# A change to a kernel

A Trainium2 kernel in raw Bass for eight cores. Each change is traced through the code before it is run; then its result is given, and at the end why.

## The inputs

From the reference program:

~~~python
D_MODEL = 1024
BATCH = 1
SEQ = 512
DEPTH = 1
CHUNK = 64
Q_BLOCK = 128
DSA_WIDTH = D_MODEL // 2
DSA_HEAD_DIM = 64
DSA_HEADS = DSA_WIDTH // DSA_HEAD_DIM
IDX_HEADS = 8
IDX_DIM = 64
TOPK_MAX = 256
HG_WIDTH = D_MODEL - DSA_WIDTH
HG_DK = 128
HG_HEADS = HG_WIDTH // HG_DK
HG_DV = HG_WIDTH // HG_HEADS
D_FF = ((8 * D_MODEL // 3 + 255) // 256) * 256
ALPHA = (2.0 * DEPTH) ** 0.25
BETA = (8.0 * DEPTH) ** -0.25
LN_EPS = 1e-5
RMS_EPS = 1e-6
SPLIT_SIZES = (DSA_WIDTH, DSA_WIDTH, DSA_WIDTH, IDX_HEADS * IDX_DIM, IDX_DIM, IDX_HEADS,
               HG_HEADS * HG_DK, HG_HEADS * HG_DK, HG_WIDTH, HG_WIDTH)
D_PROJ = sum(SPLIT_SIZES)
kernel_name = "hybrid_dsa_hgrn2_deepnorm_block"
_drawn_inputs = setup_inputs
def setup_inputs(seed: int = 0) -> dict:
    key = jax.random.key(seed)
    keys = jax.random.split(key, 16)
    f32 = jnp.float32
    x = jax.random.normal(keys[0], (BATCH, SEQ, D_MODEL), f32)
    col_scale = []
    for j, s in enumerate(SPLIT_SIZES):
        col_scale.append(jnp.full((s,), BETA if j in (2, 8) else 1.0, f32))
    col_scale = jnp.concatenate(col_scale)
    w_in = jax.random.normal(keys[1], (DEPTH, D_MODEL, D_PROJ), f32) * (D_MODEL ** -0.5) * col_scale
    w_out = jax.random.normal(keys[2], (DEPTH, D_MODEL, D_MODEL), f32) * (D_MODEL ** -0.5) * BETA
    hg_lb_logits = 0.1 * jax.random.normal(keys[3], (DEPTH + 1, HG_HEADS * HG_DK), f32)
    hg_norm_g = 1.0 + 0.02 * jax.random.normal(keys[4], (DEPTH, HG_WIDTH), f32)
    ln1_g = 1.0 + 0.02 * jax.random.normal(keys[5], (DEPTH, D_MODEL), f32)
    ln1_b = 0.02 * jax.random.normal(keys[6], (DEPTH, D_MODEL), f32)
    w_gate = jax.random.normal(keys[7], (DEPTH, D_MODEL, D_FF), f32) * (D_MODEL ** -0.5) * BETA
    w_up = jax.random.normal(keys[8], (DEPTH, D_MODEL, D_FF), f32) * (D_MODEL ** -0.5) * BETA
    w_down = jax.random.normal(keys[9], (DEPTH, D_FF, D_MODEL), f32) * (D_FF ** -0.5) * BETA
    ln2_g = 1.0 + 0.02 * jax.random.normal(keys[10], (DEPTH, D_MODEL), f32)
    ln2_b = 0.02 * jax.random.normal(keys[11], (DEPTH, D_MODEL), f32)
    return {"x": x, "w_in": w_in, "w_out": w_out, "hg_lb_logits": hg_lb_logits,
            "hg_norm_g": hg_norm_g, "ln1_g": ln1_g, "ln1_b": ln1_b, "w_gate": w_gate,
            "w_up": w_up, "w_down": w_down, "ln2_g": ln2_g, "ln2_b": ln2_b}
def setup_inputs(seed=0):
    import zlib
    import numpy as np
    out = dict(_drawn_inputs(seed))
    spreads = {}
    factors = {'hg_lb_logits': 3.249,
     'hg_norm_g': 8.0,
     'ln1_g': 2.694,
     'ln1_b': 2.732,
     'ln2_g': 2.921,
     'ln2_b': 2.83}
    for name, (base, spread) in spreads.items():
        noise = np.random.default_rng([zlib.crc32(name.encode()), seed]).standard_normal(out[name].shape)
        drawn = base * np.exp(spread * noise) if base else spread * noise
        out[name] = __import__('jax').numpy.asarray(drawn.astype(out[name].dtype))
    for name, factor in factors.items():
        out[name] = (out[name] * factor).astype(out[name].dtype)
    return out
~~~

## The kernel

This version passes the check below. Parts that the changes do not touch are left out, as marked.

~~~python
from contextlib import ExitStack
import concourse.bass as bass
from concourse import mybir
F32 = mybir.dt.float32
F32R = mybir.dt.float32r
I32 = mybir.dt.int32
ALU = mybir.AluOpType
ACT = mybir.ActivationFunctionType
CORES = 8
P = 128
SEQ, D = 512, 1024
OWN = SEQ // CORES
PRIOR = SEQ - OWN
TILES = SEQ // P
KT = D // P
HEADS, DH = 8, 64
PAIRS = HEADS // 2
TOPK = 128
HG = 4
CH = 64
PRIOR_CHUNKS = PRIOR // CH
# ... lines 22 to 25 left out
IDX_SCALE = (64 ** -0.5) * (8 ** -0.5)
# ... lines 27 to 29 left out
LEVELS = [32, 16, 8, 4, 2, 1]
NL = len(LEVELS)
# ... lines 32 to 34 left out
OWN_COLUMNS = ((1536, 2120), (0, 3656))
OUT_TILES = [4, 5, 6, 7, 0, 1, 2, 3]
# ... lines 37 to 44 stand in the diff
         + [("value", 3144, 0), ("value", 3144, 1)]
         + [("in", "dv", 1280, 256)]
         + [("out", i) for i in range(KT // 2)]
         + [("ffn", c, i) for c in range(len(CHUNKS)) for i in range(KT // ffn_tiles(c))]
# ... lines 49 to 54 stand in the diff
OUT0 = SLABS.index(("out", 0))
DOWN0 = SLABS.index(("down", 0))
# ... lines 57 to 63 stand in the diff
    if SLABS[m][:3] == ("in", "dk", 768):
        FREED.append((RING, DECAYED))
    if SLABS[m][:3] == ("in", "dv", 1024):
# ... lines 67 to 69 left out
    if SLABS[m][:3] == ("in", "dv", 1280):
        FREED += [(RING + 4 + i, m) for i in range(4)]
PLACES = RING + 8
# ... lines 73 to 82 stand in the diff
X1T_BANK = (7, 4, 2, 3)
AT_BANK = [2 * (h // 4) + h % 2 for h in range(HEADS)]
# ... lines 85 to 113 left out
def array_of(n):
    def name(m):
        kind = SLABS[m][0]
        return "ik" if SLABS[m][1] == "ik" else "in" if kind in ("own", "value") else kind
    return name(n), sum(1 for m in range(n) if name(m) == name(n))
def build(nc, xT, x_own, absent, columns, ln1_g, ln1_b, ln2_g, ln2_b, slabs, out):
    with ExitStack() as ctx:
        def sem(name):
            return ctx.enter_context(nc.semaphore(name))
        top = [16512]
        def at(name, shape, dt, offset):
            return nc.alloc_sbuf_tensor_at(name, shape, dt, offset=offset)
# ... lines 126 to 134 left out
        ident = keep("ident", [P, P])
        level_mask = keep("level_mask", [P, NL, CH // 2], I32)
        dist = keep("dist", [P, SEQ])
        gone = keep("gone", [P, SEQ])
# ... lines 139 to 146 left out
        iw2 = keep("iw2", [P, PAIRS])
# ... lines 148 to 151 left out
        chunk_sum = keep("chunk_sum", [P, HG, PRIOR_CHUNKS])
# ... lines 153 to 159 left out
        xT_hi = keep("xT_hi", [P, KT, SEQ], F32R)
        xT_lo = keep("xT_lo", [P, KT, SEQ], F32R)
        raw_at = top[0]
        ring = keep("ring", [P, RING, 2048])
# ... lines 164 to 169 stand in the diff
        kkT = keep("kkT", [P, HG, SEQ])
        G_at = top[0]
        GT = keep("GT", [P, HG, SEQ])
        yT_at = top[0]
# ... lines 174 to 181 left out
        ik2_at = top[0]
        ik2 = keep("ik2", [P, SEQ])
        score_at = top[0]
        score = keep("score", [P, SEQ])
        hq_at = top[0]
        hqT = keep("hqT", [P, HG, OWN])
        kk_own = keep("kk_own", [P, HG, OWN])
        G_own = keep("G_own", [P, HG, OWN])
        qgT = keep("qgT", [P, HG, OWN])
        AT_at = top[0]
        AT = keep("AT", [P, TILES, HG, OWN])
        AT_lo = at("AT_lo", [P, TILES, HG * OWN], F32R, AT_at)
        AT_hi = at("AT_hi", [P, TILES, HG * OWN], F32R, ik2_at)
        o_rms = keep("o_rms", [P, 2])
        hgT = keep("hgT", [P, HG, OWN])
        aT = keep("aT", [P, PAIRS, OWN])
        x_raw = at("x_raw", [P, KT, SEQ], F32, kk_at)
        keep_state = at("keep_state", [P, SEQ], F32, bm_at)
# ... lines 200 to 205 stand in the diff
        ik_hi = at("ik_hi", [P, SEQ], F32R, bm_at + 4096)
        iq_parts = at("iq_parts", [P, PAIRS, 2, OWN], F32R, bm_at + 6144)
        iq_hi = at("iq_hi", [P, PAIRS, OWN], F32R, score_at)
        own_n = at("own_n", [P, 512], F32, bm_at + 2048)
        x1 = at("x1", [P, 512], F32, hq_at + 2048)
# ... lines 211 to 220 left out
        ps = ctx.enter_context(nc.psum_tensor("ps", [P, 8, 512], F32))
        x_loaded = [sem(f"x_loaded{i}") for i in range(len(FIRST))]
        slab_loaded = [sem(f"slab_loaded{s}") for s in range(PLACES)]
        first_loaded = [sem(f"first_loaded{i}") for i in range(len(FIRST))]
# ... lines 225 to 230 stand in the diff
        unit_done, unit_out = sem("unit_done"), sem("unit_out")
        own_copied, own_ps, own_out = sem("own_copied"), sem("own_ps"), sem("own_out")
        iw_ready, ik_ready = sem("iw_ready"), sem("ik_ready")
        ik_hi_done, ik_lo_done, iq_step = sem("ik_hi_done"), sem("ik_lo_done"), sem("iq_step")
        idx_done, rel_done, acc_done, acc_shifted = (sem(s) for s in ("idx_done", "rel_done", "acc_done", "acc_shifted"))
        topk_step, mask_ready, mask_spread, bias_ready = (
            sem(s) for s in ("topk_step", "mask_ready", "mask_spread", "bias_ready"))
        lb_step, lb_exp = sem("lb_step"), sem("lb_exp")
        f_done, kk_done, ln_done, G_done = sem("f_done"), sem("kk_done"), sem("ln_done"), sem("G_done")
        suffix, own_kept, R_done, R_exp, kd_mul = (sem(s) for s in ("suffix", "own_kept", "R_done", "R_exp", "kd_mul"))
        prior_ps, prior_out = sem("prior_ps"), sem("prior_out")
        lev_sub, lev_exp, lev_mul, lev_ps, A_step = (
            sem(s) for s in ("lev_sub", "lev_exp", "lev_mul", "lev_ps", "A_step"))
        qg_exp, qg_mul = sem("qg_exp"), sem("qg_mul")
        A_hi_done, A_lo_done = sem("A_hi_done"), sem("A_lo_done")
# ... lines 246 to 253 left out
        stats_done, stats_spread = sem("stats_done"), sem("stats_spread")
        x1T_ps, x1T_act, x1T_dve, x1_step = sem("x1T_ps"), sem("x1T_act"), sem("x1T_dve"), sem("x1_step")
        silu_done, h_done, h_ps, hT_out = (sem(s) for s in ("silu_done", "h_done", "h_ps", "hT_out"))
        last_step, stored = sem("last_step"), sem("stored")
        block = ctx.enter_context(nc.Block())
        def raw(n):
            s = slot_of(n)
            return ring[:, s, :] if s < RING else more[s - RING][:]
# ... lines 262 to 276 stand in the diff
        @block.sync
        def _(sp):
            def load(n):
                before = FREED[n][1]
                if before == DECAYED:
                    sp.wait_ge(kd_mul, 1)
                elif before == LOGITS:
                    sp.wait_ge(qk_done, 2)
                elif before == TURNED:
                    sp.wait_ge(pT_done, PAIRS)
                elif before is not None:
                    wait_used(sp, before)
# ... lines 289 to 300 stand in the diff
            sp.dma_start(gone[0:OWN, :], absent.partition_broadcast(OWN).rearrange("p a s -> p (a s)")
                         ).then_inc(gone_loaded, 16)
            for n in range(OWN_SLABS[KT // 2], own_rows[0]):
                load(n)
            sp.wait_ge(lev_ps, 1)
            sp.dma_start(x1[:], x_own).then_inc(res_loaded, 16)
            for n in range(own_rows[0], parameters[0]):
                load(n)
            sp.wait_ge(unit_done, OF_KIND["y"][3] + 1)
            for t, v in ((g1, ln1_g), (b1, ln1_b), (g2, ln2_g), (b2, ln2_b)):
                for half in range(2):
                    sp.dma_start(t[OWN * half:OWN * (half + 1), :],
                                 v[:, 512 * half:512 * (half + 1)].partition_broadcast(OWN).rearrange("p a d -> p (a d)")
                                 ).then_inc(par_loaded, 16)
            for n in range(parameters[0], NS):
                load(n)
            sp.wait_ge(last_step, 2)
            sp.dma_start(out[:, 0:256], x1[:, 0:256]).then_inc(stored, 16)
            sp.wait_ge(stored, 32)
        @block.tensor
        def _(pe):
            mm, turn = nc.tensor.matmul, nc.tensor.transpose
            def three(o, a_hi, a_lo, b_hi, b_lo, first, end):
                mm(o, a_hi, b_hi, start=first, stop=False)
                mm(o, a_hi, b_lo, start=False, stop=False)
                return mm(o, a_lo, b_hi, start=False, stop=end)
            def keep_warm(count):
                for _ in range(count):
# ... lines 329 to 343 stand in the diff
                if kind == "y":
                    pe.wait_ge(A_lo_done, 1)
                    for part in range(2):
                        for i in range(TILES):
                            c = slice(i * 512 + (2 * u + part) * P, i * 512 + (2 * u + part + 1) * P)
                            last = three(ps[:, j % 2, 256 * part:256 * part + 256], hi[:, c], lo[:, c],
# ... lines 350 to 358 stand in the diff
                        for kt in range(KT):
                            c = slice(kt * 256, kt * 256 + 256)
                            last = three(ps[:, j % 2, 256 * part:256 * part + 256], xT_hi[:, kt, i * P:(i + 1) * P],
                                         xT_lo[:, kt, i * P:(i + 1) * P], hi[:, c], lo[:, c], kt == 0, kt == KT - 1)
                else:
                    for kt in tiles:
                        c = slice((2 * kt + u) * P, (2 * kt + u + 1) * P)
                        last = three(ps[:, j % 2, :], hi[:, c], lo[:, c], xT_hi[:, kt, :], xT_lo[:, kt, :],
                                     kt == 0, kt == KT - 1)
                if KT - 1 in tiles:
# ... lines 369 to 389 stand in the diff
                    for half in range(2):
                        last = mm(ps[OWN * half:OWN * (half + 1), o_bank, 0:cols], stationary,
                                  raw(n)[:, (2 * kk + half) * cols:(2 * kk + half + 1) * cols],
                                  start=first and kk == 0, stop=end and kk == len(rows) - 1)
                last.then_inc(slab_used, 1)
            def own_products(p, parts=range(KT // 2)):
# ... lines 396 to 401 stand in the diff
            def own_turned(p):
                pe.wait_ge(own_copied, p + 1)
                if p:
                    pe.wait_ge(own_out, HQ + 1)
                for g in range(4):
                    last = turn(ps[:, 3, g * P:(g + 1) * P], own_n[:, g * P:(g + 1) * P], ident[:])
                last.then_inc(own_ps, 1)
            def four_heads(keys, h0, done):
                for h in range(h0, h0 + 4):
                    a, b = DH * (h % 2), OWN * AT_HALF[h]
                    last = mm(ps[b:b + OWN, 4 + AT_BANK[h], :], own_q[a:a + DH, h // 2, :], keys(a, h // 2),
# ... lines 413 to 433 left out
            def levels():
# ... lines 435 to 439 left out
                for l, m in enumerate(LEVELS):
                    bank, c = (6, 256 + 128 * l) if l < 2 else (7, 128 * (l - 2))
                    for h in range(HG):
                        X = E[:, l, h, :]
# ... lines 444 to 473 left out
            def turn_p(g):
# ... lines 475 to 477 left out
                for j in range(TILES):
                    last = turn(ps[:, 2 + g % 2, j * P:(j + 1) * P], probs[:, g, j * P:(j + 1) * P], ident[:])
                last.then_inc(pT_done, 1)
            def weighted_values(g):
                pe.wait_ge(pT_out, 2 * (g // 2) + 2)
                bank = 4 if g < 2 else 7
                pe.wait_ge(masked, 1 if g < 2 else PAIRS)
                pe.wait_ge(unit_out, OF_KIND["dv"][1 if g < 2 else 3] + 1)
                for j in range(TILES):
                    for h in (2 * g, 2 * g + 1):
                        b, q = OWN * (h % 2), OWN * AT_HALF[h]
                        last = mm(ps[b:b + OWN, bank, (g % 2) * OWN:(g % 2 + 1) * OWN], vN[:, j, h * DH:(h + 1) * DH],
                                  pT[:, AT_BANK[h], j, q:q + OWN], start=(j == 0), stop=(j == TILES - 1))
                last.then_inc(pv_done, 1)
            def mix(i):
# ... lines 493 to 496 left out
                    pe.wait_ge(aT_out, i - 1)
                beside(MIX_BANK, OUT0 + i, 512, [(hgT if i < 2 else aT)[:, kt % 4, :] for kt in OUT_TILES[2 * i:2 * i + 2]],
# ... lines 499 to 516 stand in the diff
            unit(dk[3])
            unit(dv[0])
# ... lines 519 to 555 left out
            def turn_hidden(c):
# ... lines 557 to 559 left out
                for b in range(CHUNKS[c][1] // P):
                    last = turn(ps[:, 4 + c % 2, OWN * b:OWN * (b + 1)], h_n[OWN:P, c % 2, b * P:(b + 1) * P],
# ... lines 562 to 573 left out
        def _(act):
            def cp(o, i, scale=1.0):
                return nc.scalar.activation(o, i, ACT.Copy, scale=scale)
# ... lines 577 to 609 stand in the diff
                    c = 256 * (g // 2)
                    if g == 0:
                        act.wait_ge(mask_ready, 1)
                    cp(vN[:, 2 * u:2 * u + 2, c:c + 256], src.rearrange("p (i f) -> p i f", i=2)).then_inc(unit_out, 1)
                else:
                    cp(yT[:, 2 * g:2 * g + 2, :], src.rearrange("p (i f) -> p i f", i=2)).then_inc(unit_out, 1)
# ... lines 616 to 622 left out
            def to_heads(p, scale):
# ... lines 624 to 626 left out
                cp(own_q[:], turned_of(p), scale).then_inc(own_out, 1)
            def exps(g):
                act.wait_ge(masked, g + 1)
                nc.scalar.activation(probs[:, g, :], probs[:, g, :], ACT.Exp, bias=nmax[:, g:g + 1], scale=-1.0,
                                     accum_out=rsum[:, g:g + 1]).then_inc(exp_done, 1)
# ... lines 632 to 653 stand in the diff
                    act.wait_ge(acc_done, g - 1)
# ... lines 655 to 667 stand in the diff
            nc.scalar.activation(qgT[:], G_own[:], ACT.Exp).then_inc(qg_exp, 1)
            own_copy(1)
            act.wait_ge(lev_sub, 2 * NL)
            nc.scalar.activation(E[:], E[:], ACT.Exp).then_inc(lev_exp, 1)
            out_of(dk[2])
# ... lines 673 to 682 stand in the diff
            cp(AT[0:OWN, 3, :, :].rearrange("p h t -> p (h t)"), ps[0:OWN, 5, 256:512]).then_inc(prior_out, 1)
            act.wait_ge(prior_out, 1)
# ... lines 685 to 698 stand in the diff
            turned_p(1)
            wait_used(act, VALUE0 + 1)
            for g in range(2):
                last = nc.scalar.activation(o_sq[:, g, :], ps[:, 6, g * P:(g + 1) * P], ACT.Square,
                                            accum_out=o_rms[:, g:g + 1])
            last.then_inc(sq_done, 1)
# ... lines 705 to 754 left out
            act.dma_start(out[:, 256:512], x1[:, 256:512]).then_inc(stored, 16)
        @block.vector
        def _(dve):
# ... lines 758 to 766 stand in the diff
                                ).then_inc(lo_done, 1)
            V.memset(eps_ln[:], LN_EPS)
            V.memset(eps_rms[:], RMS_EPS)
# ... lines 770 to 784 stand in the diff
            V.tensor_tensor(lb_e[:], lb_l, lb_m[:].unsqueeze(1).broadcast_to([P, 2, HG]), ALU.subtract).then_inc(lb_step, 1)
            dve.wait_ge(lb_exp, 1)
            V.tensor_tensor(lb_m[:], lb_e[:, 0, :], lb_e[:, 1, :], ALU.add).then_inc(lb_step, 1)
            dve.wait_ge(lb_step, 3)
            V.reciprocal(lb_m[:], lb_m[:]).then_inc(lb_step, 1)
            dve.wait_ge(lb_step, 4)
# ... lines 791 to 803 stand in the diff
            dve.wait_ge(iq_step, 1)
            for odd in range(2):
                rows = slice(OWN * odd, OWN * (odd + 1))
# ... lines 807 to 813 stand in the diff
                if g == 0:
                    ins = V.tensor_scalar(acc[:], rel[:, 0, :], iw2[:, 0:1], None, ALU.mult)
                else:
                    dve.wait_ge(acc_done, g)
                    ins = V.scalar_tensor_tensor(out=acc[:], in0=rel[:, g % 2, :], scalar=iw2[:, g:g + 1], in1=acc[:],
                                                 op0=ALU.mult, op1=ALU.add)
                ins.then_inc(acc_done, 1)
            dve.wait_ge(acc_shifted, 1)
            dve.wait_ge(consts_ready, 1)
            V.tensor_tensor(score[0:OWN, :], acc[0:OWN, :], half_sum[0:OWN, :], ALU.add).then_inc(topk_step, 1)
            dve.wait_ge(topk_step, 1)
            dve.wait_ge(gone_loaded, 16)
            V.scalar_tensor_tensor(out=score[0:OWN, :], in0=gone[0:OWN, :], scalar=NEG, in1=score[0:OWN, :],
# ... lines 827 to 832 stand in the diff
                    dve.wait_ge(topk_step, t + 2)
                    if t % 2 == 0:
                        V.max(out=top8[0:OWN, :], in_=score[0:OWN, :]).then_inc(topk_step, 1)
                    else:
# ... lines 837 to 889 stand in the diff
                V.tensor_tensor_reduce(out=probs[:, g, :], in0=ps[:, 4 + g, :], in1=probs[:, g, :], scale=-1.0,
                                       scalar=3.0e38, op0=ALU.add, op1=ALU.min, accum_out=nmax[:, g:g + 1]
                                       ).then_inc(masked, 1)
            for g in range(PAIRS):
                dve.wait_ge(exp_done, g + 1)
# ... lines 895 to 901 stand in the diff
                                ).then_inc(o_normed, 1)
            dve.wait_ge(o_turned, 1)
            dve.wait_ge(hg_scaled, HG)
            V.tensor_tensor(hgT[:].rearrange("p h t -> p (h t)"), ps[:, 6, 256:512],
                            hgT[:].rearrange("p h t -> p (h t)"), ALU.mult).then_inc(r_step, 1)
            def residual(s):
                wait_used(dve, (OUT0 + KT // 2, NS)[s] - 1)
# ... lines 909 to 953 left out
        def _(pool):
# ... lines 955 to 974 left out
            g.tensor_tensor(xo[:], xT_hi[:, :, PRIOR:SEQ].bitcast(F32), xT_lo[:, :, PRIOR:SEQ].bitcast(F32), ALU.add
                            ).then_inc(xo_ready, 1)
            then(g.iota(dist[:], pattern=[[-1, SEQ]], base=PRIOR, channel_multiplier=1,
                        allow_small_or_imprecise_dtypes=True))
            then(g.tensor_scalar(dist[OWN:P, :], dist[OWN:P, :], -float(OWN), None, ALU.add))
            then(g.tensor_scalar(score[:], dist[:], 0.0, None, ALU.max))
            then(g.tensor_scalar(dist[:], dist[:], -1.0, 0.0, ALU.mult, ALU.max))
# ... lines 982 to 988 stand in the diff
                g.tensor_scalar(kkT[:, h, :], GT[:, h, :], -1.0, 1.0, ALU.mult, ALU.add).then_inc(kk_done, 1)
            G4 = GT[:].rearrange("p h (c t) -> p h c t", t=CH)
            pool.wait_ge(suffix, PRIOR_CHUNKS)
            pool.wait_ge(own_kept, 2)
            for h in range(HG):
# ... lines 994 to 999 stand in the diff
                ref = G1[:, :, m - 1:m].broadcast_to([P, HG * CH // (2 * m), m])
                g.tensor_tensor(e1, ref, G1, ALU.subtract).then_inc(lev_sub, 1)
                g.tensor_tensor(e2, G2, ref, ALU.subtract).then_inc(lev_sub, 1)
            pool.wait_ge(R_exp, 1)
            g.tensor_tensor(kkT[:, :, 0:PRIOR], GT[:, :, 0:PRIOR], kkT[:, :, 0:PRIOR], ALU.mult).then_inc(kd_mul, 1)
# ... lines 1005 to 1031 left out
    shared.update((k, np.ascontiguousarray(v)) for k, v in rows.items())
# ... lines 1033 to 1039 left out
        own = tokens[OWN * c:OWN * (c + 1)]
# ... lines 1041 to 1051 left out
~~~

## The check

Each version is built for the chip and then run in the instruction-level simulator with its race detector on. The run must end, and the outputs must be finite and agree with the reference within bounds. A version can fail by a data race, a semaphore race, a deadlock, NaN or inf, wrong values, a read of memory that it has not written, or a refusal by the build. The simulator fills memory that was never written with NaN and refuses most reads of bytes that still belong to an earlier tile.

## Change 1, to the kernel above

~~~diff
--- before.py
+++ after.py
@@ -37,8 +37,8 @@
 FFN_TILES = [0, 1, 4, 5, 2, 3, 6, 7]
 def ffn_tiles(c):
     return 2 * 512 // CHUNKS[c][1]
-SLABS = ([("in", "hf", 2632, 256), ("in", "ik", 2048, 72)]
-         + [("own", 0, 0), ("own", 0, 1), ("in", "hf", 2888, 256), ("own", 0, 2), ("own", 0, 3)]
+SLABS = ([("value", 2632, 0), ("value", 2632, 1), ("in", "ik", 2048, 72)]
+         + [("own", 0, i) for i in range(KT // 2)]
          + [("in", "dk", 512, 256)]
          + [("own", 1, i) for i in range(KT // 2)]
          + [("in", "dk", 768, 256), ("in", "dv", 1024, 256), ("x", "y", 0, 256), ("x", "y", 1, 256)]
@@ -49,6 +49,7 @@
          + [("down", q) for q in range(FT // 2)])
 NS = len(SLABS)
 NDOWN = FT // 2
+HF_SLABS = [0, 1]
 SPLIT = [n for n, s in enumerate(SLABS) if s[0] in ("in", "x")]
 OWN_SLABS = [n for n, s in enumerate(SLABS) if s[0] == "own"]
 VALUE0 = SLABS.index(("value", 3144, 0))
@@ -57,7 +58,7 @@
 FFN_SLABS = [[n for n, s in enumerate(SLABS) if s[:2] == ("ffn", c)] for c in range(len(CHUNKS))]
 RING = 11
 DECAYED, LOGITS, TURNED = "decayed", "logits", "turned"
-USED = sorted(range(NS), key=lambda n: n + 2.5 * (n == SPLIT[2]))
+USED = list(range(NS))
 FREED = [(s, None) for s in range(RING)]
 for m in USED:
     FREED.append((FREED[m][0], m))
@@ -73,10 +74,11 @@
 def slot_of(n):
     return FREED[n][0]
 def loaded(n):
-    return 16 * sum(1 for m in range(1, n + 1) if slot_of(m) == slot_of(n))
+    return 16 * sum(1 for m in range(len(HF_SLABS), n + 1) if slot_of(m) == slot_of(n))
 UNITS = [(k, u, SLABS[n][1]) for k, n in enumerate(SPLIT) for u in range(2 if SLABS[n][3] == 256 else 1)]
 OF_KIND = {kind: [j for j, v in enumerate(UNITS) if v[2] == kind] for _, _, kind in UNITS}
 NU = len(UNITS)
+IK_BANK, IW_BANK = 4, 5
 MIX_BANK, DOWN_BANK = 5, 6
 FIRST = [(0, 1), (1, 2), (2, 4), (4, 6), (6, 8)]
 PIECE_OF = [i for i, (a, b) in enumerate(FIRST) for _ in range(a, b)]
@@ -164,6 +166,7 @@
         ring_lo = at("ring_lo", [P, RING, 2048], F32R, raw_at)
         w_hi_at = top[0]
         w_hi = keep("w_hi", [P, 2, 2048], F32R)
+        w_hi_flat = w_hi[:].rearrange("p k c -> p (k c)")
         xo_at = top[0]
         xo = keep("xo", [P, KT, OWN])
         kk_at = top[0]
@@ -200,6 +203,7 @@
         rel = at("rel", [P, 2, SEQ], F32, v_at)
         acc = at("acc", [P, SEQ], F32, v_at + 4096)
         half_sum = at("half_sum", [P, SEQ], F32, v_at + 6144)
+        ik_w = at("ik_w", [P, KT * P], F32R, yT_at)
         E = at("E", [P, NL, HG, OWN], F32, yT_at)
         pT = at("pT", [P, PAIRS, TILES, P], F32, kk_at)
         ik_lo = at("ik_lo", [P, SEQ], F32R, ik2_at)
@@ -225,6 +229,7 @@
         first_hi, first_lo = sem("first_hi"), sem("first_lo")
         small_loaded, gone_loaded, res_loaded, par_loaded = (
             sem(s) for s in ("small_loaded", "gone_loaded", "res_loaded", "par_loaded"))
+        hf_done, hf_out, iw_done = sem("hf_done"), sem("hf_out"), sem("iw_done")
         hi_done, lo_done, slab_used = sem("hi_done"), sem("lo_done"), sem("slab_used")
         const_step, ident_ready, consts_ready = sem("const_step"), sem("ident_ready"), sem("consts_ready")
         xT_hi_done, xT_lo_done, xo_ready = (sem(s) for s in ("xT_hi_done", "xT_lo_done", "xo_ready"))
@@ -262,15 +267,21 @@
         def wait_slab(eng, n):
             eng.wait_ge(slab_loaded[slot_of(n)], loaded(n))
         def wait_used(eng, n):
-            if n in SPLIT:
+            if n in HF_SLABS:
+                eng.wait_ge(hf_done, HG)
+            elif n == SPLIT[0]:
+                eng.wait_ge(iw_done, 1)
+            elif n in SPLIT:
                 eng.wait_ge(unit_done, sum(1 for k, _, _ in UNITS if SPLIT[k] <= n))
             else:
-                eng.wait_ge(slab_used, sum(1 for m in range(n + 1) if m not in SPLIT))
+                eng.wait_ge(slab_used, sum(1 for m in range(n + 1) if m not in SPLIT and m not in HF_SLABS))
         def ik_raw(n):
             return raw(n)[:, 0:KT * 72].rearrange("p (k c) -> p k c", c=72)[:, :, 0:DH]
         def ik_parts(w):
-            v = w[:, 0:KT * P].rearrange("p (k c) -> p k c", c=P)
+            v = w.rearrange("p (k c) -> p k c", c=P)
             return v[:, :, 0:DH], v[:, :, DH:P]
+        def unit_bank(j):
+            return IK_BANK if UNITS[j][2] == "ik" else j % 2
         def blocks(t, m):
             v = t.rearrange("p h (b t) -> p (h b) t", t=2 * m)
             return v[:, :, 0:m], v[:, :, m:2 * m]
@@ -289,12 +300,12 @@
                 name, row = array_of(n)
                 size = slabs[name].shape[2]
                 sp.dma_start(raw(n)[:, 0:size], slabs[name][row]).then_inc(slab_loaded[slot_of(n)], 16)
-            first = slabs[array_of(0)[0]][0]
+            name, row = array_of(0)
             for i, (a, b) in enumerate(FIRST):
-                sp.dma_start(raw(0)[:, 256 * a:256 * b], first[:, 256 * a:256 * b]).then_inc(first_loaded[i], 16)
+                c = slice(512 * (a % 4), 512 * (a % 4 + b - a))
+                sp.dma_start(raw(a // 4)[:, c], slabs[name][row + a // 4][:, c]).then_inc(first_loaded[i], 16)
                 sp.dma_start(x_raw[:, a:b, :], xT[:, a:b, :]).then_inc(x_loaded[i], 16)
             sp.dma_start(small_t[:], columns).then_inc(small_loaded, 16)
-            load(1)
             own_rows, parameters = ([n for n, f in enumerate(FREED[:NS]) if f[1] == e] for e in (LOGITS, VALUE0 + 1))
             for n in range(2, OWN_SLABS[KT // 2]):
                 load(n)
@@ -329,15 +340,10 @@
                     mm(ps[:, 1, 0:P], ident[:], ident[:], start=True, stop=True)
             def unit(j, tiles=range(KT)):
                 k, u, kind = UNITS[j]
-                n = SPLIT[k]
-                s = slot_of(n)
-                if kind == "ik":
-                    wait_slab(pe, n)
-                    pe.wait_ge(xo_ready, 1)
-                    for kt in range(KT):
-                        mm(ps[0:OWN, 4, 0:8], xo[:, kt, :], raw(n)[:, kt * 72 + DH:kt * 72 + 72],
-                           start=kt == 0, stop=kt == KT - 1)
-                pe.wait_ge(lo_done, k)
+                s = slot_of(SPLIT[k])
+                pe.wait_ge(lo_done, k + 1)
+                if kind == "dk":
+                    pe.wait_ge(hf_out, HG)
                 if j >= 2:
                     pe.wait_ge(unit_out, j - 1)
                 hi, lo = w_hi[:, k % 2, :], ring_lo[:, s, :]
@@ -350,9 +356,9 @@
                                          AT_hi[:, i, :], AT_lo[:, i, :], i == 0, i == TILES - 1)
                 elif kind == "ik":
                     for kt in range(KT):
-                        both = hi[:, kt * P:(kt + 1) * P]
-                        mm(ps[:, j % 2, :], both, xT_hi[:, kt, :], start=kt == 0, stop=False)
-                        last = mm(ps[:, j % 2, :], both, xT_lo[:, kt, :], start=False, stop=kt == KT - 1)
+                        both = ik_w[:, kt * P:(kt + 1) * P]
+                        mm(ps[:, IK_BANK, :], both, xT_hi[:, kt, :], start=kt == 0, stop=False)
+                        last = mm(ps[:, IK_BANK, :], both, xT_lo[:, kt, :], start=False, stop=kt == KT - 1)
                 elif kind == "dv":
                     for part in range(2):
                         i = 2 * u + part
@@ -369,21 +375,30 @@
                     last.then_inc(unit_done, 1)
             def first_units():
                 for kt in range(KT):
-                    for u in range(2):
-                        c = slice((2 * kt + u) * P, (2 * kt + u + 1) * P)
-                        if u == 0:
-                            pe.wait_ge(first_hi, PIECE_OF[kt] + 1)
-                            pe.wait_ge(xT_hi_done, kt + 1)
-                        mm(ps[:, u, :], w_hi[:, 0, c], xT_hi[:, kt, :], start=kt == 0, stop=False)
-                    for u in range(2):
-                        c = slice((2 * kt + u) * P, (2 * kt + u + 1) * P)
-                        if u == 0:
-                            pe.wait_ge(first_lo, PIECE_OF[kt] + 1)
-                            pe.wait_ge(xT_lo_done, kt + 1)
-                        mm(ps[:, u, :], ring_lo[:, 0, c], xT_hi[:, kt, :], start=False, stop=False)
-                        last = mm(ps[:, u, :], w_hi[:, 0, c], xT_lo[:, kt, :], start=False, stop=kt == KT - 1)
+                    c = [slice(512 * kt + P * h, 512 * kt + P * (h + 1)) for h in range(HG)]
+                    low = ring_lo[:, kt // 4, :]
+                    cl = [slice(512 * (kt % 4) + P * h, 512 * (kt % 4) + P * (h + 1)) for h in range(HG)]
+                    pe.wait_ge(first_hi, PIECE_OF[kt] + 1)
+                    pe.wait_ge(xT_hi_done, kt + 1)
+                    if kt < KT - 1:
+                        for h in range(HG):
+                            mm(ps[:, h, :], w_hi_flat[:, c[h]], xT_hi[:, kt, :], start=kt == 0, stop=False)
+                    pe.wait_ge(first_lo, PIECE_OF[kt] + 1)
+                    pe.wait_ge(xT_lo_done, kt + 1)
+                    for h in range(HG):
                         if kt == KT - 1:
-                            last.then_inc(unit_done, 1)
+                            mm(ps[:, h, :], w_hi_flat[:, c[h]], xT_hi[:, kt, :], start=False, stop=False)
+                        mm(ps[:, h, :], low[:, cl[h]], xT_hi[:, kt, :], start=False, stop=False)
+                        last = mm(ps[:, h, :], w_hi_flat[:, c[h]], xT_lo[:, kt, :], start=False, stop=kt == KT - 1)
+                        if kt == KT - 1:
+                            last.then_inc(hf_done, 1)
+            def index_weights():
+                wait_slab(pe, SPLIT[0])
+                pe.wait_ge(xo_ready, 1)
+                for kt in range(KT):
+                    last = mm(ps[0:OWN, IW_BANK, 0:8], xo[:, kt, :], raw(SPLIT[0])[:, kt * 72 + DH:kt * 72 + 72],
+                              start=kt == 0, stop=kt == KT - 1)
+                last.then_inc(iw_done, 1)
             def beside(o_bank, n, cols, rows, first, end):
                 wait_slab(pe, n)
                 for kk, stationary in enumerate(rows):
@@ -396,6 +411,8 @@
                 pe.wait_ge(xo_ready, 1)
                 if p:
                     pe.wait_ge(own_copied, p)
+                else:
+                    pe.wait_ge(hf_out, HG)
                 for i in parts:
                     beside(2, OWN_SLABS[p * KT // 2 + i], 512, [xo[:, kt, :] for kt in (2 * i, 2 * i + 1)],
                            i == 0, i == KT // 2 - 1)
@@ -499,18 +516,15 @@
                        i == 0, i == KT // 2 - 1)
             pe.wait_ge(ident_ready, 1)
             keep_warm(7)
-            hf, dk, dv, y = (OF_KIND[kind] for kind in ("hf", "dk", "dv", "y"))
+            dk, dv, y = (OF_KIND[kind] for kind in ("dk", "dv", "y"))
             first_units()
             unit(OF_KIND["ik"][0])
-            own_products(0, range(0, 3))
-            unit(hf[2], range(0, 4))
-            own_products(0, range(3, 4))
-            unit(hf[2], range(4, KT))
+            index_weights()
+            own_products(0)
+            unit(dk[0])
             own_turned(0)
-            unit(hf[3])
+            unit(dk[1])
             index()
-            unit(dk[0])
-            unit(dk[1])
             own_products(1)
             unit(dk[2])
             own_turned(1)
@@ -577,33 +591,33 @@
             def split_hi(k):
                 n = SPLIT[k]
                 wait_slab(act, n)
-                if k >= 2:
+                if k >= 3:
                     wait_used(act, SPLIT[k - 2])
+                elif k:
+                    act.wait_ge(hf_done, HG)
                 if SLABS[n][1] == "ik":
-                    ins = cp(ik_parts(w_hi[:, k % 2, :])[0], ik_raw(n))
+                    ins = cp(ik_parts(ik_w[:])[0], ik_raw(n))
                 else:
                     ins = cp(w_hi[:, k % 2, :], raw(n))
                 ins.then_inc(hi_done, 1)
             for i, (a, b) in enumerate(FIRST):
-                cols = slice(256 * a, 256 * b)
+                cols = slice(512 * (a % 4), 512 * (a % 4 + b - a))
                 act.wait_ge(first_loaded[i], 16)
-                cp(w_hi[:, 0, cols], raw(0)[:, cols]).then_inc(first_hi, 1)
+                cp(w_hi[:, a // 4, cols], raw(a // 4)[:, cols]).then_inc(first_hi, 1)
                 act.wait_ge(x_loaded[i], 16)
                 for kt in range(a, b):
                     cp(xT_hi[:, kt, :], x_raw[:, kt, :]).then_inc(xT_hi_done, 1)
-            split_hi(1)
+            split_hi(0)
             act.wait_ge(lb_step, 2)
             nc.scalar.activation(lb_e[:], lb_e[:], ACT.Exp).then_inc(lb_exp, 1)
             def out_of(j):
                 k, u, kind = UNITS[j]
                 act.wait_ge(unit_done, j + 1)
                 g = OF_KIND[kind].index(j)
-                src = ps[:, j % 2, :]
+                src = ps[:, unit_bank(j), :]
                 if kind == "ik":
-                    cp(ik2[0:OWN, :], ps[0:OWN, j % 2, :])
-                    cp(half_sum[0:OWN, :], ps[OWN:P, j % 2, :]).then_inc(unit_out, 1)
-                elif kind == "hf":
-                    nc.scalar.activation(kkT[:, g, :], src, ACT.Sigmoid).then_inc(unit_out, 1)
+                    cp(ik2[0:OWN, :], src[0:OWN, :])
+                    cp(half_sum[0:OWN, :], src[OWN:P, :]).then_inc(unit_out, 1)
                 elif kind == "dk":
                     cp(kT[:, g, :], src).then_inc(unit_out, 1)
                 elif kind == "dv":
@@ -632,22 +646,27 @@
             def turned_p(g):
                 act.wait_ge(pT_done, g + 1)
                 cp(pT[:, g, :, :].rearrange("p j q -> p (j q)"), ps[:, 2 + g % 2, :]).then_inc(pT_out, 1)
-            hf, dk, dv, y = (OF_KIND[kind] for kind in ("hf", "dk", "dv", "y"))
-            out_of(hf[0])
-            out_of(hf[1])
-            split_hi(2)
+            dk, dv, y = (OF_KIND[kind] for kind in ("dk", "dv", "y"))
+            for h in range(HG):
+                act.wait_ge(hf_done, h + 1)
+                nc.scalar.activation(kkT[:, h, :], ps[:, h, :], ACT.Sigmoid).then_inc(hf_out, 1)
             out_of(OF_KIND["ik"][0])
+            act.wait_ge(iw_done, 1)
             for half in range(2):
-                last = cp(iw2[OWN * half:OWN * (half + 1), :], ps[0:OWN, 4, half:8:2], IDX_SCALE)
+                last = cp(iw2[OWN * half:OWN * (half + 1), :], ps[0:OWN, IW_BANK, half:8:2], IDX_SCALE)
             last.then_inc(iw_ready, 1)
             act.wait_ge(ik_ready, 2)
             cp(ik_hi[:], ik2[:]).then_inc(ik_hi_done, 1)
+            split_hi(1)
+            for h in range(HG):
+                act.wait_ge(kk_done, h + 1)
+                nc.scalar.activation(GT[:, h, :], GT[:, h, :], ACT.Ln).then_inc(ln_done, 1)
             own_copy(0)
-            out_of(hf[2])
+            out_of(dk[0])
             to_heads(IQ, 1.0)
             cp(hqT[:], turned_of(HQ)).then_inc(own_out, 1)
-            split_hi(3)
-            out_of(hf[3])
+            split_hi(2)
+            out_of(dk[1])
             for g in range(PAIRS):
                 act.wait_ge(idx_done, g + 1)
                 if g >= 2:
@@ -655,13 +674,7 @@
                 nc.scalar.activation(rel[:, g % 2, :], ps[:, 4 + g, :], ACT.Relu).then_inc(rel_done, 1)
             act.wait_ge(acc_done, PAIRS)
             cp(half_sum[0:OWN, :], acc[OWN:P, :]).then_inc(acc_shifted, 1)
-            split_hi(4)
-            for h in range(HG):
-                act.wait_ge(kk_done, h + 1)
-                nc.scalar.activation(GT[:, h, :], GT[:, h, :], ACT.Ln).then_inc(ln_done, 1)
-            out_of(dk[0])
-            out_of(dk[1])
-            split_hi(5)
+            split_hi(3)
             act.wait_ge(R_done, HG)
             nc.scalar.activation(GT[:, :, 0:PRIOR], GT[:, :, 0:PRIOR], ACT.Exp).then_inc(R_exp, 1)
             act.wait_ge(own_kept, 2)
@@ -673,10 +686,8 @@
             to_heads(DQ, DH ** -0.5)
             nc.scalar.activation(hgT[:], turned_of(HGATE), ACT.Silu).then_inc(own_out, 1)
             out_of(dk[3])
-            split_hi(6)
+            split_hi(4)
             out_of(dv[0])
-            act.wait_ge(mask_ready, 2)
-            cp(gone[OWN:P, :], gone[0:OWN, :]).then_inc(mask_spread, 1)
             act.wait_ge(prior_ps, 1)
             cp(AT[:, 0:2, :, :].rearrange("p i h t -> p (i h t)"), ps[:, 4, :])
             cp(AT[:, 2, :, :].rearrange("p h t -> p (h t)"), ps[:, 5, 0:256])
@@ -685,14 +696,16 @@
             act.wait_ge(A_step, 1 + NL)
             cp(AT_hi[:], AT[:].rearrange("p i h t -> p i (h t)")).then_inc(A_hi_done, 1)
             out_of(dv[1])
-            split_hi(7)
+            split_hi(5)
+            act.wait_ge(mask_ready, 2)
+            cp(gone[OWN:P, :], gone[0:OWN, :]).then_inc(mask_spread, 1)
             out_of(y[0])
             exps(0)
             exps(1)
             out_of(y[1])
             exps(2)
             exps(3)
-            split_hi(8)
+            split_hi(6)
             out_of(y[2])
             out_of(y[3])
             turned_p(0)
@@ -758,9 +771,9 @@
             V = nc.vector
             def split_lo(k):
                 n = SPLIT[k]
-                dve.wait_ge(hi_done, k)
+                dve.wait_ge(hi_done, k + 1)
                 if SLABS[n][1] == "ik":
-                    hi, lo = ik_parts(w_hi[:, k % 2, :])
+                    hi, lo = ik_parts(ik_w[:])
                     V.tensor_tensor(lo, ik_raw(n), hi.bitcast(F32), ALU.subtract).then_inc(lo_done, 1)
                     return
                 V.tensor_tensor(ring_lo[:, slot_of(n), :], raw(n), w_hi[:, k % 2, :].bitcast(F32), ALU.subtract
@@ -770,15 +783,15 @@
             for h in range(HEADS):
                 V.memset(neg_slope[OWN * AT_HALF[h]:OWN * AT_HALF[h] + OWN, AT_BANK[h]:AT_BANK[h] + 1], -(2.0 ** -(h + 1)))
             for i, (a, b) in enumerate(FIRST):
-                cols = slice(256 * a, 256 * b)
+                cols = slice(512 * (a % 4), 512 * (a % 4 + b - a))
                 dve.wait_ge(first_hi, i + 1)
-                V.tensor_tensor(ring_lo[:, 0, cols], raw(0)[:, cols], w_hi[:, 0, cols].bitcast(F32), ALU.subtract
+                V.tensor_tensor(ring_lo[:, a // 4, cols], raw(a // 4)[:, cols], w_hi[:, a // 4, cols].bitcast(F32), ALU.subtract
                                 ).then_inc(first_lo, 1)
                 for kt in range(a, b):
                     dve.wait_ge(xT_hi_done, kt + 1)
                     V.tensor_tensor(xT_lo[:, kt, :], x_raw[:, kt, :], xT_hi[:, kt, :].bitcast(F32), ALU.subtract
                                     ).then_inc(xT_lo_done, 1)
-            split_lo(1)
+            split_lo(0)
             dve.wait_ge(small_loaded, 16)
             V.tensor_tensor(lb_m[:], lb_l[:, 0, :], lb_l[:, 1, :], ALU.max).then_inc(lb_step, 1)
             dve.wait_ge(lb_step, 1)
@@ -791,13 +804,30 @@
             V.tensor_tensor(lb[:], lb_e[:, 0, :], lb_m[:], ALU.mult).then_inc(lb_step, 1)
             dve.wait_ge(lb_step, 5)
             V.tensor_scalar(one_lb[:], lb[:], -1.0, 1.0, ALU.mult, ALU.add).then_inc(lb_step, 1)
-            split_lo(2)
             dve.wait_ge(unit_out, OF_KIND["ik"][0] + 1)
             V.tensor_tensor(ik2[OWN:P, :], ik2[0:OWN, :], half_sum[0:OWN, :], ALU.add).then_inc(ik_ready, 1)
             dve.wait_ge(ik_ready, 1)
             V.tensor_tensor(ik2[0:OWN, :], ik2[0:OWN, :], half_sum[0:OWN, :], ALU.add).then_inc(ik_ready, 1)
             dve.wait_ge(ik_hi_done, 1)
             V.tensor_tensor(ik_lo[:], ik2[:], ik_hi[:].bitcast(F32), ALU.subtract).then_inc(ik_lo_done, 1)
+            split_lo(1)
+            G4 = GT[:].rearrange("p h (c t) -> p h c t", t=CH)
+            for h in range(HG):
+                dve.wait_ge(ln_done, h + 1)
+                dve.wait_ge(consts_ready, 1)
+                V.tensor_tensor_scan(out=GT[:, h, :], data0=keep_state[:], data1=GT[:, h, :], initial=0.0,
+                                     op0=ALU.mult, op1=ALU.add).then_inc(G_done, 1)
+            dve.wait_ge(G_done, HG)
+            V.tensor_copy(G_own[:], GT[:, :, PRIOR:SEQ]).then_inc(own_kept, 1)
+            dve.wait_ge(kk_done, HG)
+            V.tensor_copy(kk_own[:], kkT[:, :, PRIOR:SEQ]).then_inc(own_kept, 1)
+            for t, c in enumerate(reversed(range(PRIOR_CHUNKS))):
+                if t == 0:
+                    ins = V.tensor_copy(chunk_sum[:, :, c], G4[:, :, c, CH - 1])
+                else:
+                    dve.wait_ge(suffix, t)
+                    ins = V.tensor_tensor(chunk_sum[:, :, c], chunk_sum[:, :, c + 1], G4[:, :, c, CH - 1], ALU.add)
+                ins.then_inc(suffix, 1)
             dve.wait_ge(own_out, IQ + 1)
             dve.wait_ge(consts_ready, 1)
             V.tensor_copy(iq_hi[:], own_q[:]).then_inc(iq_step, 1)
@@ -807,7 +837,7 @@
                 V.tensor_copy(iq_parts[0:OWN, :, odd, :], iq_hi[rows, :, :]).then_inc(iq_step, 1)
                 V.tensor_tensor(iq_parts[OWN:P, :, odd, :], own_q[rows, :, :], iq_hi[rows, :, :].bitcast(F32), ALU.subtract
                                 ).then_inc(iq_step, 1)
-            split_lo(3)
+            split_lo(2)
             dve.wait_ge(iw_ready, 1)
             for g in range(PAIRS):
                 dve.wait_ge(rel_done, g + 1)
@@ -827,6 +857,23 @@
                                    op0=ALU.mult, op1=ALU.add).then_inc(topk_step, 1)
             dve.wait_ge(topk_step, 2)
             V.tensor_scalar(gone[0:OWN, :], gone[0:OWN, :], FAR, None, ALU.mult).then_inc(mask_ready, 1)
+            def spread_levels():
+                dve.wait_ge(lev_ps, 1)
+                V.copy_predicated(out=AT[OWN:P, TILES - 1, :, :],
+                                  mask=ident[OWN:P, OWN:P].bitcast(I32).unsqueeze(1).broadcast_to([OWN, HG, OWN]),
+                                  data=ps[OWN:P, 6, 0:256].rearrange("p (h t) -> p h t", t=OWN)).then_inc(A_step, 1)
+                for l, m in enumerate(LEVELS):
+                    bank, c = (6, 256 + 128 * l) if l < 2 else (7, 128 * (l - 2))
+                    dve.wait_ge(A_step, l + 1)
+                    dst = AT[OWN:P, TILES - 1, :, :].rearrange("p h (b t) -> p h b t", t=2 * m)[:, :, :, m:2 * m]
+                    msk = level_mask[OWN:P, l, :].rearrange("p (b t) -> p b t", t=m).unsqueeze(1
+                          ).broadcast_to([OWN, HG, CH // (2 * m), m])
+                    src = ps[OWN:P, bank, c:c + 128].rearrange("p (h b t) -> p h b t", h=HG, t=m)
+                    V.copy_predicated(out=dst, mask=msk, data=src).then_inc(A_step, 1)
+            def low_scores():
+                dve.wait_ge(A_hi_done, 1)
+                V.tensor_tensor(AT_lo[:], AT[:].rearrange("p i h t -> p i (h t)"), AT_hi[:].bitcast(F32), ALU.subtract
+                                ).then_inc(A_lo_done, 1)
             taken = [0]
             def select_keys(count):
                 for t in range(taken[0], min(taken[0] + count, TOPK // 4)):
@@ -837,53 +884,24 @@
                         V.match_replace(out=score[0:OWN, :], in_to_replace=top8[0:OWN, :], in_values=score[0:OWN, :],
                                         imm_value=TAKEN).then_inc(topk_step, 1)
                 taken[0] += count
-            select_keys(6)
-            G4 = GT[:].rearrange("p h (c t) -> p h c t", t=CH)
-            for h in range(HG):
-                dve.wait_ge(ln_done, h + 1)
-                dve.wait_ge(consts_ready, 1)
-                V.tensor_tensor_scan(out=GT[:, h, :], data0=keep_state[:], data1=GT[:, h, :], initial=0.0,
-                                     op0=ALU.mult, op1=ALU.add).then_inc(G_done, 1)
+            split_lo(3)
+            select_keys(21)
             split_lo(4)
-            split_lo(5)
-            dve.wait_ge(G_done, HG)
-            V.tensor_copy(G_own[:], GT[:, :, PRIOR:SEQ]).then_inc(own_kept, 1)
-            dve.wait_ge(kk_done, HG)
-            V.tensor_copy(kk_own[:], kkT[:, :, PRIOR:SEQ]).then_inc(own_kept, 1)
-            for t, c in enumerate(reversed(range(PRIOR_CHUNKS))):
-                if t == 0:
-                    ins = V.tensor_copy(chunk_sum[:, :, c], G4[:, :, c, CH - 1])
-                else:
-                    dve.wait_ge(suffix, t)
-                    ins = V.tensor_tensor(chunk_sum[:, :, c], chunk_sum[:, :, c + 1], G4[:, :, c, CH - 1], ALU.add)
-                ins.then_inc(suffix, 1)
+            select_keys(7)
+            spread_levels()
+            select_keys(2)
+            low_scores()
             select_keys(TOPK)
             dve.wait_ge(topk_step, 2 + TOPK // 4)
             dve.wait_ge(mask_ready, 1)
             V.tensor_scalar(score[0:OWN, :], score[0:OWN, :], TAKEN, FAR, ALU.not_equal, ALU.mult).then_inc(bias_ready, 1)
             dve.wait_ge(bias_ready, 1)
             V.tensor_tensor(gone[0:OWN, :], score[0:OWN, :], gone[0:OWN, :], ALU.add).then_inc(mask_ready, 1)
-            split_lo(6)
-            dve.wait_ge(lev_ps, 1)
-            V.copy_predicated(out=AT[OWN:P, TILES - 1, :, :],
-                              mask=ident[OWN:P, OWN:P].bitcast(I32).unsqueeze(1).broadcast_to([OWN, HG, OWN]),
-                              data=ps[OWN:P, 6, 0:256].rearrange("p (h t) -> p h t", t=OWN)).then_inc(A_step, 1)
-            for l, m in enumerate(LEVELS):
-                bank, c = (6, 256 + 128 * l) if l < 2 else (7, 128 * (l - 2))
-                dve.wait_ge(A_step, l + 1)
-                dst = AT[OWN:P, TILES - 1, :, :].rearrange("p h (b t) -> p h b t", t=2 * m)[:, :, :, m:2 * m]
-                msk = level_mask[OWN:P, l, :].rearrange("p (b t) -> p b t", t=m).unsqueeze(1
-                      ).broadcast_to([OWN, HG, CH // (2 * m), m])
-                src = ps[OWN:P, bank, c:c + 128].rearrange("p (h b t) -> p h b t", h=HG, t=m)
-                V.copy_predicated(out=dst, mask=msk, data=src).then_inc(A_step, 1)
-            dve.wait_ge(A_hi_done, 1)
-            V.tensor_tensor(AT_lo[:], AT[:].rearrange("p i h t -> p i (h t)"), AT_hi[:].bitcast(F32), ALU.subtract
-                            ).then_inc(A_lo_done, 1)
             dve.wait_ge(mask_spread, 1)
             for g in range(PAIRS):
                 V.scalar_tensor_tensor(out=probs[:, g, :], in0=dist[:], scalar=neg_slope[:, g:g + 1], in1=gone[:],
                                        op0=ALU.mult, op1=ALU.add).then_inc(bias_ready, 1)
-            split_lo(7)
+            split_lo(5)
             for g in range(PAIRS):
                 dve.wait_ge(qk_done, g // 2 + 1)
                 dve.wait_ge(bias_ready, 2 + g)
@@ -895,7 +913,7 @@
                 V.reciprocal(rinv[:, g:g + 1], rsum[:, g:g + 1]).then_inc(rinv_done, 1)
                 dve.wait_ge(rinv_done, g + 1)
                 V.tensor_scalar(probs[:, g, :], probs[:, g, :], rinv[:, g:g + 1], None, ALU.mult).then_inc(normed, 1)
-            split_lo(8)
+            split_lo(6)
             dve.wait_ge(rms_done, 1)
             for g in range(2):
                 V.tensor_scalar(o_n[:, g, :], ps[:, 6, g * P:(g + 1) * P], o_rms[:, g:g + 1], None, ALU.mult
@@ -982,7 +1000,7 @@
             g.tensor_tensor(dist[:], dist[:], score[:], ALU.add).then_inc(consts_ready, 1)
             pool.wait_ge(lb_step, 6)
             for h in range(HG):
-                pool.wait_ge(unit_out, OF_KIND["hf"][h] + 1)
+                pool.wait_ge(hf_out, h + 1)
                 g.tensor_scalar(GT[:, h, :], kkT[:, h, :], one_lb[:, h:h + 1], lb[:, h:h + 1], ALU.mult, ALU.add
                                 ).then_inc(f_done, 1)
                 pool.wait_ge(f_done, h + 1)
@@ -994,6 +1012,7 @@
                 g.tensor_tensor(G4[:, h, 0:PRIOR_CHUNKS, :],
                                 chunk_sum[:, h, :].unsqueeze(2).broadcast_to([P, PRIOR_CHUNKS, CH]),
                                 G4[:, h, 0:PRIOR_CHUNKS, :], ALU.subtract).then_inc(R_done, 1)
+            pool.wait_ge(lo_done, 4)
             for l, m in enumerate(LEVELS):
                 G1, G2 = blocks(G_own[:], m)
                 e1, e2 = blocks(E[:, l, :, :], m)
~~~

### Trace

**Step 1. Hunks in order.**
- `SLABS`: the two `hf` slabs become `("value", 2632, 0/1)` at 0 and 1, with `ik` at 2 and own at 3..6.
- `HF_SLABS`, `USED`, `loaded`: slot freeing order and load counts.
- `IK_BANK, IW_BANK = 4, 5`: PSUM banks.
- `w_hi_flat`, and `ik_w` at `yT_at`: new views.
- Semaphores `hf_done`, `hf_out`, `iw_done`; `wait_used`, `ik_parts`, `unit_bank`.
- sync: the first loads fill ring slots 0 and 1, and `load(1)` goes.
- tensor: `unit`, `first_units` (banks 0..3), `index_weights`, `own_products`, unit order.
- scalar: `split_hi` numbering, sigmoids, earlier `Ln`, later `mask_spread`.
- vector: `split_lo` numbering, scans moved before the index, `spread_levels` and `low_scores` moved inside the key selection.
- gpsimd: `hf_out` wait, and `lo_done >= 4` before `E`.

**Step 2. Slab indices.** The order is 0,1 hf; 2 ik; 3..6 own; 7 dk; 8..11 own; 12 dk; 13 dv; 14,15 y; 16,17 value; 18 dv. `SPLIT` = [2, 7, 12, 13, 14, 15, 18]. Units: 0 ik; 1..4 dk; 5,6 dv; 7..10 y; 11,12 dv. From 7 on, the indices equal the earlier ones. `array_of(0)` gives ("in", 0), and slab 1 is row 1. The host packing lines are left out; `("value", 3144, i)` is a form they already serve.

**Step 3. Do reloads of the ring respect the readers?** Slab 11 takes slot 0 and slab 12 slot 1, both after `hf_done >= 4`. Slab 13 takes slot 2 after `iw_done >= 1`. PE runs the ik unit, gated by `lo_done >= 1`, before `index_weights`, so the ACT and DVE reads of slab 2 also come first. `loaded(2)` = 16 and `loaded(11)` = 16, because slabs 0 and 1 signal `first_loaded` instead. The counts agree.

**Step 4. First products.** Piece (4,6) gives a//4 = 1 and columns 0:1024; piece (6,8) gives 1024:2048. `w_hi_flat` at 512·kt reads the same bytes: kt = 5 is 2560 = 2048 + 512. Each bank 0..3 starts at kt = 0 and stops at kt = 7, where the hi·hi product is issued inside the last loop, so no term is missing. `keep_warm` wrote bank 1 on the same engine, where matmuls complete in order.

**Step 5. Can a PSUM bank be reused too early?** dk unit 1 takes bank 1 and unit 2 bank 0, both behind `hf_out >= 4`. Unit 3 waits for `unit_out >= 2`, which releases bank 1. `own_products(0)` in bank 2 also waits for `hf_out >= 4`. Bank 3 is reached after `own_copied`, issued by ACT after the sigmoids. Banks 4 and 5 are next used by `index()`, whose waits are left out. Its query operand comes from `own_out`, which ACT signals after both its bank reads.

**Step 6. w_hi reuse.** k = 1 and 2 wait for `hf_done >= 4`; k = 3 waits for slab 7 used, which is `unit_done >= 3`. Slot k−2 is free there. `ik_w` keeps k = 0 out of `w_hi` altogether.

**Step 7. ik_w against its overlay.** `ik_w` is 4096 bytes at `yT_at`, past the end of `x_raw` (16384 bytes = kkT + GT). `E` begins at the same place. Pool waits for `lo_done >= 4`; DVE's `split_lo(3)` waits for `hi_done >= 4`; ACT's `split_hi(3)` waits for `unit_done >= 3`. The ik unit was the first of those three, so its reads precede the writes to `E`.

**Step 8. Does the earlier scan chain block?** ACT's `Ln` waits for `kk_done`, which pool gives after `lb_step` 6 and `hf_out`. DVE issued the lb steps earlier, and ACT's `lb_exp` and the sigmoids are also ahead. `ln_done` then feeds the scans, `own_kept` 2 and `suffix` 7. Each is signalled before the first wait on it, and no cycle shows.

**Step 9. The selection.** `TOPK // 4` = 32 trips. DVE now issues 21, `split_lo(4)`, 7 (t = 21..27), `spread_levels()`, 2 (t = 28, 29), `low_scores()`, then t = 30, 31. Each trip reads or rewrites `score[0:OWN, :]`. The final `not_equal` reads it once more. Does anything released by `spread_levels` touch `score`?

**Step 10. Follow A_step.** `spread_levels` makes 1 + 6 = 7 increments. ACT has `act.wait_ge(A_step, 1 + NL)` and then `cp(AT_hi[:], ...)`. The layout is:
- `ik2_at = top[0]`, `ik2` [P, 512] float32: 2048 bytes.
- `score_at = top[0]`, `score` [P, 512]: the next 2048 bytes.
- `AT_hi = at("AT_hi", [P, TILES, HG * OWN], F32R, ik2_at)`: 4·256·4 = 4096 bytes.

`AT_hi` therefore covers all of `score` on all 128 partitions. Its tiles 2 and 3 are exactly the `score` bytes.

**Step 11. Is there another order?** Formerly the seven `A_step` increments followed the last read of `score`, so that wait protected the overlay. Now ACT may write `AT_hi` from the seventh increment on, while DVE runs t = 28 (`max` over `score`) and t = 29 (`match_replace` writing `score`). ACT's `mask_ready >= 2` wait, which would imply the selection had ended, now stands later, after `split_hi(5)`. ACT's preceding waits, `prior_ps` and `prior_out`, say nothing of `topk_step` 30. The suspicion stands: two engines access the same SBUF bytes with no order.

**Step 12. What follows even without overlap in time.** `low_scores` waits for `A_hi_done`, so trips 30, 31 and the final compare read decay products instead of scores. `match_replace` at t = 31 may also write into `AT_hi`, which PE's y units read behind `A_lo_done` only. That is a second unordered pair, and the selected keys would also be wrong.

**Step 13. Remaining places.** `split_lo(4)` needs `hi_done` 5, given after dk[3]; PE reaches that with `lo_done >= 3`. `split_lo(5)` and `split_lo(6)` match `split_hi(5)` and `split_hi(6)`. No hang appears in the printed lines. The new operands keep one PSUM input and the dtypes already used.

**Step 14. Weighing.** The `AT_hi` over `score` conflict exists on every schedule, because no semaphore orders ACT's copy against trips 28 and 29. A detector should report it before any output is compared, so wrong values rank second. The hidden slab packing and `index()` waits are smaller risks. The forecast is a data race on SBUF.

Verdict before the run: it fails with a data race (chance of passing: 3 in 100).

### Result

The version failed with a data race.

~~~text
RaceCondition: Single-core race (core 0)
WRITE(AT_hi_92) without proper synchronization with prior op READ(score_85) which is DVE instruction #98, but this WRITE is only synchronized with DVE instructions through #97.
Prior Instruction I-1747 : DVE Max wait:S[topk_step]>=30 out=[dt.float32@top8_60_set:[[8, 64], [1, 8]]] in=[dt.float32@score_85_set:[[512, 64], [1, 512]]]  update:S[topk_step]++1
Current Instruction I-1456 : ACT Activation wait:S[A_step]>=7 out=[dt.float32r@AT_hi_92_set:[[1024, 128], [1, 1024]]] in=[dt.float32@AT_90_set:[[1024, 128], [1, 1024]], 0, 1, 0] func=ActivationFunctionType.Copy  update:S[A_hi_done]++1
~~~

## Trying a fix

Steps 10 to 12 found it: the AT_hi copy's A_step>=7 wait covers DVE only through #97, `spread_levels`, not #98, the `max` at t = 28. The repair tried here puts mask_ready 2, score's last read, before the copy and before `low_scores`, which would otherwise block DVE.

~~~diff
--- before.py
+++ after.py
@@ -695,8 +695,8 @@
             act.wait_ge(prior_out, 1)
             act.wait_ge(A_step, 1 + NL)
+            act.wait_ge(mask_ready, 2)
             cp(AT_hi[:], AT[:].rearrange("p i h t -> p i (h t)")).then_inc(A_hi_done, 1)
             out_of(dv[1])
             split_hi(5)
-            act.wait_ge(mask_ready, 2)
             cp(gone[OWN:P, :], gone[0:OWN, :]).then_inc(mask_spread, 1)
             out_of(y[0])
@@ -890,6 +890,4 @@
             select_keys(7)
             spread_levels()
-            select_keys(2)
-            low_scores()
             select_keys(TOPK)
             dve.wait_ge(topk_step, 2 + TOPK // 4)
@@ -898,4 +896,5 @@
             dve.wait_ge(bias_ready, 1)
             V.tensor_tensor(gone[0:OWN, :], score[0:OWN, :], gone[0:OWN, :], ALU.add).then_inc(mask_ready, 1)
+            low_scores()
             dve.wait_ge(mask_spread, 1)
             for g in range(PAIRS):
~~~

The copy into AT_hi now follows all 32 trips, the compare and the final add, so no access to score remains open. DVE reaches mask_ready 2 without A_hi_done, and ACT reaches mask_spread after the copy, so no cycle appears in the printed lines. No count or address changes. The remaining risk is a second race in the reordered overlays or in waits of left-out lines, hidden until now. Chance of passing: 77 in 100.

The patched version passed the check.

The pass confirms that the order through `mask_ready` 2 removes the reported pair and adds no deadlock; it does not test either move alone, and the patched version was not run on a chip. The patch cures the fault and keeps `spread_levels` inside the selection. It gives up the early `low_scores`, and `out_of(dv[1])` and `split_hi(5)` again wait for the mask. Separate bytes for `AT_hi` would be another place to mend.

## Why change 1 failed

The deciding rule comes from the Trainium skill's big-picture page: engines run in parallel and only semaphores order them. Before the change two things protected `score`: DVE reached the instructions of `spread_levels` only after the selection, and ACT passed its `mask_ready` wait ahead of the copy. On a chip, even a schedule in which the copy and trips 28 and 29 do not overlap in time is harmed: DVE waits for the copy in `low_scores`, so the last two trips work on overwritten scores (not run).

The trace in hindsight. The forecast before the first run was right. Steps 10 and 11 decided it: the byte overlay, and an `A_step` wait that no longer implies the end of the selection. Step 5 rested partly on the left-out waits of `index()`, and step 2 on the left-out packing of the slabs. The patched version keeps both parts and passed in the simulator. Step 12's second fault, `match_replace` at t = 31 writing bytes that the y units read, is absent from the patched version, where all trips end before ACT writes `AT_hi`. That step's "behind `A_lo_done` only" was too wide: `y[2]` and `y[3]` also wait for `lo_done >= 6`, which `split_lo(5)` gives after the selection, so the second unordered pair concerns `y[0]` and `y[1]`.

To carry over. When a block is moved ahead of part of a loop on the same engine, list the buffers that its semaphore increments release on other engines, and check by byte offsets that none overlays what the remaining trips still read or write.
